# A change to a kernel

A Trainium2 kernel in raw Bass. Each change is traced through the code before it is run; then its result is given, and at the end why.

## The inputs

From the reference program:

~~~python
D_MODEL = 1024
BATCH = 1
SEQ = 1024
DEPTH = 2
DEC_BATCH = 8
DEC_SEQ = 8
PAST_LEN = 2048
PAGE_SIZE = 128
N_A = DEPTH // 2
N_B = DEPTH - N_A
D_RNN = D_MODEL
N_LRU_BLOCKS = 4
LRU_BW = D_RNN // N_LRU_BLOCKS
CONV_W = 4
C_GATE = 8.0
N_HEADS = 16
N_KV_HEADS = 4
HEAD_DIM = 64
GROUP = N_HEADS // N_KV_HEADS
WINDOW = 128
ATTN_BLOCK = WINDOW
N_BUCKETS = 32
MAX_DISTANCE = 128
D_FF = 3 * D_MODEL
FFN_CONV_W = 3
EPS = 1e-6
NEG_INF = -1e30
kernel_name = "yoco_rglru_swa_sink_convffn_step"
~~~

The reference program's inputs, by name, type and shape:

~~~text
x_prompt: float32 [1, 1024, 1024]
x_sample: float32 [8, 8, 1024]
state_lru_h: float32 [1, 8, 1024]
state_lru_conv: float32 [1, 8, 3, 1024]
state_ffn_conv: float32 [2, 8, 2, 3072]
cache_k_win: float32 [8, 128, 4, 64]
cache_v_win: float32 [8, 128, 4, 64]
a_norm: float32 [1, 1024]
a_w_in: float32 [1, 1024, 2048]
a_conv_w: float32 [1, 4, 1024]
a_conv_b: float32 [1, 1024]
a_gate_r_w: float32 [1, 4, 256, 256]
a_gate_r_b: float32 [1, 1024]
a_gate_i_w: float32 [1, 4, 256, 256]
a_gate_i_b: float32 [1, 1024]
a_lambda: float32 [1, 1024]
a_w_out: float32 [1, 1024, 1024]
kv_norm: float32 [1024]
w_kv: float32 [1024, 512]
b_kv: float32 [512]
k_norm: float32 [64]
b_norm: float32 [1, 1024]
w_q: float32 [1, 1024, 1024]
b_q: float32 [1, 1024]
q_norm: float32 [1, 64]
sinks: float32 [1, 16]
w_o: float32 [1, 1024, 1024]
b_o: float32 [1, 1024]
rel_bias: float32 [32, 16]
f_norm: float32 [2, 1024]
f_w_up: float32 [2, 1024, 6144]
f_conv_w: float32 [2, 3, 3072]
f_conv_b: float32 [2, 3072]
f_w_down: float32 [2, 3072, 1024]
~~~

## The kernel

This version passes the check below. Parts that the changes do not touch are left out, as marked.

~~~python
from contextlib import ExitStack
import numpy as np
import concourse.bass as bass
from concourse import mybir
P = 128
F32 = mybir.dt.float32
F32R = mybir.dt.float32r
ACT = mybir.ActivationFunctionType
ALU = mybir.AluOpType
AX_X = mybir.AxisListType.X
ds = bass.ds
D = 1024
SEQ = 1024
DEC_B = 8
DEC_T = 8
NS = DEC_B * DEC_T
T = SEQ + NS
KD = D // P
LRU_BLOCKS = 4
CONV_W = 4
D_FF = 3 * D
FT = D_FF // P
FFN_W = 3
HEADS = 16
KV_HEADS = 4
HD = 64
WIN = 128
# ... lines 28 to 35 left out
FB = 6
NFB = FT // FB
FV = 384
# ... lines 39 to 46 left out
(C_ANORM, C_CONVW, C_CONVB, C_RB, C_IB, C_LAM, C_KVN, C_BN, C_FN, C_BO, C_BQ, C_BKV, C_SCONV, C_SH) = \
# ... lines 48 to 50 left out
NPB = 4
# ... lines 52 to 60 left out
class Tally:
    def __init__(self, eng, sem):
        self.eng, self.sem, self.at = eng, sem, 0
    def mark(self, ins):
        ins.then_inc(self.sem, 1)
        self.at = self.at + 1
    def settle(self):
        self.eng.wait_ge(self.sem, self.at)
def wait(eng, sem, value):
    if not isinstance(value, int) or value > 0:
        eng.wait_ge(sem, value)
def build(nc, A):
    with ExitStack() as ctx:
        def sem(name):
            return ctx.enter_context(nc.semaphore(name))
        base = (nc.sbuf_base + 63) // 64 * 64
        top = [base]
        def at(name, shape, dt, offset):
            return nc.alloc_sbuf_tensor_at(name, shape, dt, offset=offset)
# ... lines 80 to 85 left out
        reg_a = top[0]
        sa = take("sa", [P, 2 * FB, T], F32R)
        reg_c = top[0]
        sc4 = take("sc4", [P, 4, T], F32R)
        reg_b = top[0]
        sb = take("sb", [P, 2 * FB, T], F32R)
        reg_end = top[0]
        raw = [take(f"raw{s}", [P, KD * P], F32) for s in range(2)]
        whi = [take(f"whi{s}", [P, KD * P], F32R) for s in range(2)]
        wlo = [take(f"wlo{s}", [P, KD * P], F32R) for s in range(2)]
        convin = take("convin", [P, 1120], F32)
        y = take("y", [P, T], F32)
# ... lines 98 to 103 stand in the diff
        fstash = take("fstash", [P, FT, 2 + 2 * DEC_B], F32)
        ident = take("ident", [P, P], F32)
        ones = take("ones", [P, P], F32)
        blockones = take("blockones", [P, P], F32)
        epst = take("epst", [P, 1], F32)
        hst = take("hst", [P, 2, 2 * TB], F32)
        qkn = take("qkn", [P, 2], F32)
        sp = take("sp", [P, 2, KD], F32)
        spt = take("spt", [P, 4, KD], F32)
        h0a = take("h0a", [P, 2, DEC_B], F32)
# ... lines 114 to 116 left out
        stat = take("stat", [P, 3, 4 * NPB], F32)
# ... lines 118 to 123 left out
        xchi = at("xchi", [P, 2, T], F32R, reg_b + KD * T * 4)
        xclo = at("xclo", [P, 2, T], F32R, reg_b + (KD + 2) * T * 4)
        xcf = at("xcf", [P, 4, T], F32, reg_b + KD * T * 4)
        sc4f = at("sc4f", [P, 4, T], F32, reg_c)
# ... lines 128 to 143 left out
        top[0] = reg_c
# ... lines 145 to 159 left out
        ps = ctx.enter_context(nc.psum_tensor("ps", [P, 8, 512], F32))
# ... lines 161 to 163 left out
        bank_ready = [sem(f"bank_ready{b}") for b in range(6)]
# ... lines 165 to 175 left out
        tr_ready = sem("tr_ready")
# ... lines 177 to 181 left out
        sq_added = sem("sq_added")
        stat_ready = sem("stat_ready")
        stat_sqrt = sem("stat_sqrt")
        xn_mult = sem("xn_mult")
        xn_hi = sem("xn_hi")
        xn_lo = sem("xn_lo")
        xn_lo_pool = sem("xn_lo_pool")
        xs_hi = sem("xs_hi")
        xs_lo = sem("xs_lo")
# ... lines 191 to 196 stand in the diff
        stash_done = sem("stash_done")
        gelu_done = sem("gelu_done")
        hhi_done = sem("hhi_done")
# ... lines 200 to 206 stand in the diff
        root_ready = sem("root_ready")
        scan_done = sem("scan_done")
        hlast_done = sem("hlast_done")
        z_ready = sem("z_ready")
        z_hi = sem("z_hi")
        z_lo = sem("z_lo")
# ... lines 213 to 258 left out
        strip_dram = nc.dram_tensor("strip", [HEADS * P * FV], F32, kind="Internal").ap()
        x_dram = nc.dram_tensor("x_spill", [P * KD * T], F32, kind="Internal").ap().rearrange("(p k t) -> p k t", p=P, k=KD)
        strip_in_sb = at("strip_in_sb", [BUCKETS + 1, FV + HEADS], F32, reg_v)
        ksq = at("ksq", [P, T], F32, reg_v + 4 * 960)
        strip_sb2 = at("strip_sb2", [HEADS, FV], F32, reg_v + 4 * (FV + HEADS))
        assert reg_v + NB * 256 * 4 <= reg_c and reg_v + 4 * 960 + T * 4 <= reg_c
        def chunk(c):
            return ds(CHUNKS[c][0], CHUNKS[c][1])
        def bank(b, c):
            return ps[:, b, 0:CHUNKS[c][1]]
        def sp_view(buf, hist):
            w = SEQ + hist
            return buf[:, 0:w], buf[:, w:w + DEC_B * (DEC_T + hist)].rearrange("p (b t) -> p b t", b=DEC_B)
        def gate_tiles(c, m):
# ... lines 273 to 284 stand in the diff
            return ap.rearrange("p (b c) -> p b c", c=KB)
        def requests(ap):
            return ap.rearrange("p (b t) -> p b t", b=DEC_B)
        def w_cols(w, col):
            return w.rearrange("(k p) n -> p k n", p=P)[:, :, ds(col, P)]
        setup = [("x", tt, half) for tt in range(9) for half in range(2)]
        setup += [(kind, half) for kind in "pf" for half in range(2)]
        SET_BANK = [0, 1, 2, 3, 4, 5] + [1, 2, 4, 5, 1, 2] + [1, 4, 2, 5, 2, 5] + [7, 7, 6, 7]
        SET_END = [6, 12, 18]
        NSET = len(setup)
        in_sums = hst[:, 0, 0:9]
        N_ROWS = 9
# ... lines 297 to 349 left out
        def job_out(job, bank_no):
# ... lines 351 to 357 left out
            _, tt, h = job
# ... lines 359 to 388 left out
        PT_BANK = (4, 5, 7)
# ... lines 390 to 395 left out
        def half_out(m):
            i, h = halves[m]
            bk, buf = PT_BANK[m % 3], pt_buffer(i)
# ... lines 399 to 443 left out
        def _(eng):
            def token_rows(tt):
                if tt < 8:
                    src, dst = A["x_prompt"][0, tt * P:(tt + 1) * P, :], xrows[:, tt, :]
                else:
                    src, dst = A["x_sample"].rearrange("b t d -> (b t) d"), xrows[0:NS, 8, :]
                eng.dma_start(dst, src).then_inc(rows_in[tt], 16)
            def parameter_rows():
# ... lines 452 to 456 left out
                for r, src in rows:
                    eng.dma_start(prow[r:r + src.shape[0], :], src).then_inc(prm_in, 16)
# ... lines 459 to 516 left out
            with nc.allow_non_contiguous_dma(reason="64 single elements each"):
                for e in range(2):
                    for i, name in enumerate(("q_norm", "k_norm")):
                        src = A[name][0, :] if name == "q_norm" else A[name]
# ... lines 521 to 525 left out
            with nc.allow_non_contiguous_dma(reason="a few single elements"):
                eng.dma_start(sinkb[:, :], bass.AP(A["sinks"].tensor, 0, [[0, P], [1, HEADS]])).then_inc(sink_in, 16)
                for r in range(4):
                    for j in range(4):
                        p0 = 32 * r + DEC_T * j
                        src = bass.AP(A["sinks"].tensor, j, [[0, DEC_T], [4, KV_HEADS], [1, 1]])
# ... lines 532 to 539 left out
            def ffn(layer, n0):
                up, down = A["f_w_up"][layer], A["f_w_down"][layer]
                with eng.Fori(0, NFB) as b:
# ... lines 543 to 545 left out
                    with eng.Fori(0, KD // 2) as i:
                        for s in range(2):
                            src = down.rearrange("(k p) n -> p k n", p=P)[:, ds(b * FB, FB), ds(i * 256 + s * P, P)]
# ... lines 549 to 573 left out
            def bias_rows():
# ... lines 575 to 578 left out
                for g in range(KV_HEADS):
                    for c0, k0, w in ((WIN, WIN, WIN), (0, 1, WIN - 1)):
                        src = bass.AP(strip_dram.tensor, WIN - 1 + k0 + 4 * g * P * FV,
                                      [[FV - 1, P], [P * FV, 4], [1, w]])
                        eng.dma_start(bias[:, 4 * g:4 * g + 4, c0:c0 + w], src).then_inc(bias_in[g], 16)
            def request_data():
                eng.wait_ge(bank_ready[5], N_O)
                eng.dma_start(cv[:, :, :], A["cache_v_win"].rearrange("r w h d -> w r (h d)")).then_inc(cv_in, 16)
                for r in range(4):
                    for j in range(4):
                        src = bass.AP(strip_dram.tensor, WIN + j * P * FV,
# ... lines 590 to 663 left out
        def _(pe):
            pe.wait_ge(const_ready, 4)
            def set_up(first, end):
                for m in range(first, end):
                    job, bk = setup[m], SET_BANK[m]
                    before_m = [i for i in range(m) if SET_BANK[i] == bk]
                    if before_m:
                        pe.wait_ge(tr_act if before_m[-1] % 2 == 0 else tr_dve, before_m[-1] // 2 + 1)
                    if job[0] == "p":
                        pe.wait_ge(prm_in, 16 * N_PRM)
                        for i in range(4):
                            k = 4 * job[1] + i
                            last = pe.transpose(ps[:, bk, i * NPROW:(i + 1) * NPROW], prow[:, k * P:(k + 1) * P],
                                                ident[NS:NS + NPROW, NS:NS + NPROW])
                    elif job[0] == "f":
                        pe.wait_ge(frm_in, 16 * N_FRM)
                        for i in range(12):
                            k = 12 * job[1] + i
                            last = pe.transpose(ps[:, bk, i * NFROW:(i + 1) * NFROW], frow[:, k * P:(k + 1) * P],
                                                ident[0:NFROW, 0:NFROW])
                    else:
                        _, tt, h = job
                        w = P if tt < 8 else NS
                        pe.wait_ge(rows_in[tt], 16)
                        for i in range(4):
                            k = 4 * h + i
                            last = pe.transpose(ps[:, bk, i * w:(i + 1) * w], xrows[0:w, tt, k * P:(k + 1) * P],
                                                ident[0:w, 0:w])
                    last.then_inc(tr_ready, 1)
# ... lines 693 to 712 left out
            def split_done(p, v=None):
                def before(c, k):
# ... lines 715 to 736 left out
            def normed(u):
                def before(c, k):
# ... lines 739 to 991 left out
            def scores(p):
                a, _, b = steps[2 * p]
# ... lines 994 to 1046 left out
            def values(p):
                a, _, b = steps[2 * p]
# ... lines 1049 to 1060 left out
                else:
                    pe.wait_ge(cache_gap, 2)
                    pe.wait_ge(vnew_in, 16 * DEC_B)
# ... lines 1064 to 1093 left out
            def out_step(k, pieces):
                pe.wait_ge(z_lo, Z_LO + k + 1)
                for s, c in pieces:
# ... lines 1097 to 1104 left out
                    if k == KD - 1:
                        last.then_inc(bank_ready[3 * s + c], 1)
# ... lines 1107 to 1146 left out
        def _(act):
            def set_up(first, end):
                for m in range(first, end, 2):
                    act.wait_ge(tr_ready, m + 1)
                    view, dst = job_out(setup[m], SET_BANK[m])
                    act.activation(dst, view, ACT.Copy).then_inc(tr_act, 1)
            def prep(n, s, cols, phase=""):
                act.wait_ge(raw_ready[s], raw_count_at(n, phase))
                wait(act, bank_ready[3 * s + 2], n)
                act.activation(whi[s][:, 0:cols], raw[s][:, 0:cols], ACT.Copy).then_inc(hi_ready[s], 1)
            def prep_gates(n, s):
                act.wait_ge(raw_ready[s], 16 * (n + 2))
                act.wait_ge(bank_ready[3 * s + 2], n)
                act.activation(whi[s][:, 0:4 * P], raw[s][:, 0:4 * P], ACT.Copy).then_inc(hi_ready[s], 2)
# ... lines 1161 to 1167 left out
            def norm_hi(u, chunks, m, between=None):
                for c in chunks:
                    for k in range(KD):
                        act.wait_ge(xn_mult, 24 * u + 8 * c + k + 1)
                        act.activation(m[0][k][:, chunk(c)], norm_buffer(u, 8 * c + k), ACT.Copy).then_inc(xn_hi, 1)
# ... lines 1173 to 1177 left out
            def row_squares(tt):
                w = P if tt < 8 else NS
                wait(act, sq_done, tt)
# ... lines 1181 to 1197 left out
            def first_chunk_in(k):
                if k in (1, 3, 5):
                    row_squares((k - 1) // 2 + 3)
                elif k in (2, 4, 6):
                    set_up(SET_END[0] + k - 2, SET_END[0] + k - 1)
# ... lines 1203 to 1206 left out
            def second_chunk_in(k):
                if k in (0, 2, 4):
                    row_squares(k // 2 + 6)
                elif k in (1, 3, 5):
                    set_up(SET_END[1] + k - 1, SET_END[1] + k)
                if k == 4:
                    row_roots(2)
# ... lines 1214 to 1224 stand in the diff
                    act.wait_ge(bank_ready[3 * s + c], n + 1)
                    lo, w = CHUNKS[c]
                    b = 3 * s + c
                    if c == 2:
                        act.activation(gs[:, :, hist:], requests(ps[:, b, SEQ - lo:w]), ACT.Copy)
                        w = SEQ - lo
                    act.activation(gp[:, hist + lo:hist + lo + w], ps[:, b, 0:w], ACT.Copy).then_inc(bank_free[b], 1)
            def lru_block(c, first=False, last=False):
# ... lines 1233 to 1245 stand in the diff
                        act.activation(split_a[0][k][:, chunk(ch)], z[:, k, chunk(ch)], ACT.Copy).then_inc(z_hi, 1)
                def branch(s, n, prepare):
                    for ch in range(3):
                        b = 3 * s + ch
                        act.wait_ge(bank_ready[b], n + 1)
                        apart()
                        act.activation(z[:, ds(2 * c + s, 1), chunk(ch)], bank(b, ch).rearrange("p (o t) -> p o t", o=1),
# ... lines 1253 to 1257 left out
                def tanh(m):
                    kt = 2 * c + m
                    act.activation(root_scratch(m, first, last), gate_tiles(c, m)[0], ACT.Tanh, scale=sp[:, 0, ds(kt, 1)])\
                       .then_inc(tanh_done, 1)
                wait(act, hlast_done, 2 * c)
                wait(act, z_ready, 2 * c)
# ... lines 1264 to 1272 stand in the diff
                    if both:
                        return ((0, 4 * c + 2 + m, C_RB), (1, 4 * c + 2 + m, C_IB))
                    return ((1, 4 * c + 1 + m, C_RB), (0, 4 * c + 2 + m, C_IB))
                for m in range(2):
                    kt = 2 * c + m
                    for i, (t, (s, n, col)) in enumerate(zip(gate_tiles(c, m), gate_places(m))):
                        for ch in range(3):
                            b = 3 * s + ch
                            apart()
                            act.wait_ge(bank_ready[b], n + 1)
                            act.activation(t[:, chunk(ch)], bank(b, ch), ACT.Sigmoid,
                                           bias=pcol[:, ds(kt, 1), col]).then_inc(bank_free[b], 1)
                            if m == 1 and ch == 1:
                                prep(n + 1, s, KD * P)
                        if both and i == 0:
                            act.wait_ge(bank_free[s * 3 + 2], n + 1)
                            tanh(m)
                act.wait_ge(bank_free[5], 4 * c + (4 if both else 3))
# ... lines 1291 to 1297 stand in the diff
                    kt, t = 2 * c + m, gate_tiles(c, m)[0]
                    apart()
                    act.wait_ge(tanh_done, kt + 1)
# ... lines 1301 to 1307 stand in the diff
            with act.Fori(1, LRU_BLOCKS - 1) as c:
                lru_block(c)
# ... lines 1310 to 1315 stand in the diff
                act.wait_ge(sq_added, sq_base(v) + 6 * i + 3 * s + c - 2)
                apart()
                act.activation(t1[:, chunk(c)].rearrange("p (o t) -> p o t", o=1),
                               x[:, ds(2 * i + s, 1), chunk(c)], ACT.Square).then_inc(sq_done, 1)
            def residual(n, i, v, gain, big, last_cols, phase, weights_first=False):
                for s in range(2):
# ... lines 1322 to 1353 left out
            def state_copy(layer, m):
                _, view, dst = state_jobs(layer)[m]
                act.wait_ge(fst_tr, STATE0[layer] + m + 1)
                act.activation(dst, view, ACT.Copy).then_inc(fst_cp, 1)
# ... lines 1358 to 1367 left out
            def end_copy(m):
                act.wait_ge(tr_ready, NSET + m + 1)
                view, dst = end_out(m)
                act.activation(dst, view, ACT.Copy).then_inc(tr_act, 1)
            def ffn(layer, n0, phase):
                hhi = (sa, sb)[layer]
                def block_(b, last):
                    nb = n0 + b * (FB + KD // 2)
                    def tile(j, next_cols):
# ... lines 1377 to 1379 left out
                        act.wait_ge(conv_done, 2 * (KD + f) + 2)
                        act.activation(y[:, :], y[:, :], ACT.Gelu_apprx_tanh).then_inc(gelu_done, 1)
                        for c in range(3):
                            act.wait_ge(bank_free[3 + c], n + 1)
                            apart()
                            act.activation(hhi[:, ds(j, 1), chunk(c)], y[:, chunk(c)].rearrange("p (o t) -> p o t", o=1),
                                           ACT.Copy).then_inc(hhi_done, 1)
# ... lines 1387 to 1419 left out
            act.wait_ge(stash_done, KD + FT)
            def token_root(i):
                act.wait_ge(hmean, means_at(i) + 1)
                act.activation(hst[:, i % 2, :], head_sums(i), ACT.Sqrt, bias=epst[:, 0:1]).then_inc(hroot, 1)
# ... lines 1424 to 1427 left out
            def prep_out(m):
                _, view, dst = prep_job_of(m)
# ... lines 1430 to 1434 left out
                act.activation(dst, view, ACT.Copy).then_inc(prep_cp, 1)
# ... lines 1436 to 1452 left out
            act.activation(strip_sb2[:, :], ps[0:HEADS, 7, 0:FV], ACT.Copy).then_inc(strip_cp, 1)
# ... lines 1454 to 1462 left out
            src = strip_sb2[:, :].rearrange("h (o v) -> h o v", o=1).broadcast_to([HEADS, P, FV])
            act.dma_start(strip_dram.rearrange("(h r v) -> h r v", h=HEADS, r=P), src).then_inc(strip_out, 16)
# ... lines 1465 to 1488 left out
            def query_out(t, c):
                n, b = N_Q + t // 2, 3 * (t % 2) + c
                act.wait_ge(bank_ready[b], n + 1)
                act.activation(qz[:, t, chunk(c)], bank(b, c), ACT.Identity, bias=pcol[:, t, C_BQ:C_BQ + 1])\
                   .then_inc(bank_free[b], 1)
            def query_squares(t):
# ... lines 1495 to 1497 left out
                act.activation(squares_of(2 + t)[:, 0:T], qz[:, t, :], ACT.Square).then_inc(hsq, 1)
# ... lines 1499 to 1517 left out
            def last_squares(c):
# ... lines 1519 to 1522 left out
                act.activation(convin[:, chunk(c)], qz[:, t, chunk(c)], ACT.Square).then_inc(hsq, 1)
# ... lines 1524 to 1528 left out
            def in_between(n):
# ... lines 1530 to 1532 left out
                elif n == 1:
                    act.wait_ge(hmean, means_at(KD + 2))
                    act.activation(hst[:, 1, :], head_sums(KD + 1), ACT.Copy).then_inc(hcopied, 1)
                elif n == 6:
                    act.wait_ge(hcopied, 1)
                    act.activation(hst[:, 1, :], hst[:, 1, :], ACT.Sqrt, bias=epst[:, 0:1]).then_inc(hroot, 1)
                elif n == 2 * NB + 1:
                    prep(N_O, 1, KD * P, "o")
                elif n >= NSTEP - 2:
                    act.wait_ge(o_copied, NB + 1)
                    k = n - (NSTEP - 2)
                    act.activation(split_o[0][k], qz[:, k, :], ACT.Copy).then_inc(z_hi, 1)
            def exps(i):
# ... lines 1546 to 1553 left out
                for j, w in enumerate(rows):
                    ins = act.activation(w, w, ACT.Exp, bias=st[:, 0, j:j + 1], scale=-1.0, accum_out=st[:, 1, j:j + 1])
                ins.then_inc(exp_done, 1)
            def copies(i):
                if i == 2:
                    act.wait_ge(hnorm, norms_at(KD))
                for m in halves_of(i):
                    if m % 2 == 0:
                        view, dst = half_out(m)
                        act.wait_ge(pt_ready, m + 1)
                        act.activation(dst, view, ACT.Copy).then_inc(pt_act, 1)
# ... lines 1565 to 1570 left out
            act.wait_ge(win_out, 16 * (3 + 2 * DEC_B))
            for k in range(KD // 2, KD):
                act.wait_ge(o_copied, NPAIR)
                act.activation(split_o[0][k], qz[:, k, :], ACT.Copy).then_inc(z_hi, 1)
# ... lines 1575 to 1582 left out
        def _(dve):
# ... lines 1584 to 1590 left out
            def set_up(first, end):
                for m in range(first + 1, end, 2):
                    dve.wait_ge(tr_ready, m + 1)
                    view, dst = job_out(setup[m], SET_BANK[m])
                    dve.tensor_copy(dst, view).then_inc(tr_dve, 1)
            def prep(n, s, cols):
                dve.wait_ge(hi_ready[s], n + 1)
                dve.tensor_tensor(wlo[s][:, 0:cols], raw[s][:, 0:cols], whi[s][:, 0:cols].bitcast(F32), ALU.subtract)\
                   .then_inc(lo_ready[s], 1)
            def prep_gates(n, s):
                dve.wait_ge(hi_ready[s], n + 2)
                dve.tensor_tensor(wlo[s][:, 0:4 * P], raw[s][:, 0:4 * P], whi[s][:, 0:4 * P].bitcast(F32), ALU.subtract)\
                   .then_inc(lo_ready[s], 2)
# ... lines 1604 to 1606 left out
            def norm(u, c, m, times, between=None):
                for j in range(KD + 1):
# ... lines 1609 to 1613 left out
                    if j >= 1:
                        k = j - 1
                        if k % 2 == 0:
                            dve.wait_ge(xn_mult, 24 * u + i)
                            dve.wait_ge(xn_hi, 24 * u + i)
                            dve.tensor_tensor(m[1][k][:, chunk(c)], norm_buffer(u, i - 1),
                                              m[0][k][:, chunk(c)].bitcast(F32), ALU.subtract).then_inc(xn_lo, 1)
                        if between:
                            between(k)
            def norm_in(c, between):
                dve.wait_ge(in_spread, c + 1)
                dve.wait_ge(tr_act, SET_END[c] // 2)
                dve.wait_ge(tr_dve, SET_END[c] // 2)
# ... lines 1627 to 1630 left out
            def row_inverse(c):
                dve.wait_ge(in_root, c + 1 + (c == 2))
                if c < 2:
                    dve.reciprocal(in_sums[:, 3 * c:3 * c + 3], in_sums[:, 3 * c:3 * c + 3]).then_inc(in_inv, 1)
                    return
                dve.reciprocal(in_sums[:, 6:8], in_sums[:, 6:8])
                dve.reciprocal(in_sums[0:NS, 8:9], in_sums[0:NS, 8:9]).then_inc(in_inv, 1)
# ... lines 1638 to 1650 left out
            def second_chunk_in(k):
                if k in (1, 3, 6):
                    m = SET_END[1] + 2 * (1, 3, 6).index(k)
                    set_up(m, m + 2)
                elif k == 5:
                    row_inverse(2)
            norm_in(0, first_chunk_in)
            norm_in(1, second_chunk_in)
            norm_in(2, None)
# ... lines 1660 to 1666 stand in the diff
            seq.mark(dve.tensor_scalar(spt[:, 2, :], lam, -1.0, 0.0, ALU.mult, ALU.max))
# ... lines 1668 to 1682 stand in the diff
                dve.wait_ge(hist_ready, hists)
                yp, ys = y[:, 0:SEQ], requests(y[:, SEQ:T])
                for i in range(taps):
                    t = taps - 1 - i
                    for o, g, m in ((yp, gp[:, t:t + SEQ], "p"), (ys, gs[:, :, t:t + DEC_T], "s")):
                        if i == 0:
                            ins = dve.tensor_scalar(o, g, w(t), b, ALU.mult, ALU.add)
                        else:
                            ins = dve.scalar_tensor_tensor(o, g, w(t), o, ALU.mult, ALU.add)
                        if i < taps - 1:
                            seq.mark(ins)
                        else:
                            ins.then_inc(conv_done, 1)
                    if i < taps - 1:
                        seq.settle()
            def lru_block(c, start, first=False, last=False):
                both = first or last
# ... lines 1700 to 1711 stand in the diff
                    prep_gates(4 * c + 2, 1)
                else:
                    prep(4 * c + 3, 1, KD * P)
# ... lines 1715 to 1723 stand in the diff
                    dve.scalar_tensor_tensor(yb, yb, 1.0, root_scratch(m, first, last), ALU.add, ALU.mult).then_inc(one_a2, 1)
                    first1 = requests(ta[:, SEQ:T])[:, :, 0]
                    h0 = pcol[:, ds(kt, 1), C_SH:C_SH + DEC_B].rearrange("p o b -> p (o b)")
                    seq.mark(dve.tensor_tensor(h0a[:, m, :], first1, h0, ALU.mult))
                    seq.settle()
                    seq.mark(dve.tensor_scalar(first1, first1, 0.0, None, ALU.mult))
                def scan(m):
# ... lines 1731 to 1752 stand in the diff
                gated(1)
                seq.settle()
                decay(0)
                decay(1)
                scan(0)
                if not last:
                    scan(1)
                    if not both:
                        prep(4 * c + 4, 1, KD * P)
                    return
                def mixed(m):
                    kt = 2 * c + m
                    dve.wait_ge(scan_done, kt + 1)
# ... lines 1766 to 1768 left out
                    dve.tensor_tensor(z[:, kt, :], z[:, kt, :], gate_tiles(c, m)[1], ALU.mult).then_inc(z_ready, 1)
                def low(k):
                    dve.wait_ge(z_hi, 3 * (KD - 2) + k - (KD - 2) + 1)
                    dve.tensor_tensor(split_a[1][k], z[:, k, :], split_a[0][k].bitcast(F32), ALU.subtract).then_inc(z_lo, 1)
# ... lines 1773 to 1784 left out
            def added(n, i, s, c, bias_col):
                b = 3 * s + c
                dve.wait_ge(bank_ready[b], n + 1)
                xt = x[:, ds(2 * i + s, 1), chunk(c)].rearrange("p o t -> p (o t)")
                if bias_col is None:
                    ins = dve.tensor_tensor(xt, bank(b, c), xt, ALU.add)
                else:
                    ins = dve.scalar_tensor_tensor(xt, bank(b, c), pcol[:, ds(2 * i + s, 1), bias_col], xt,
                                                   ALU.add, ALU.add)
                ins.then_inc(bank_free[b], 1)
            def residual(n, i, next_cols, bias_col=None, low=None):
                for s in range(2):
# ... lines 1797 to 1799 left out
                    if low:
# ... lines 1801 to 1805 left out
                        dve.scalar_tensor_tensor(flat[0], flat[1], pcol[:, ds(kt, 1), gain], flat[2].bitcast(F32),
                                                 ALU.mult, ALU.subtract).then_inc(xs_lo, 1)
# ... lines 1808 to 1834 left out
            def end_copy(m):
                dve.wait_ge(tr_ready, NSET + m + 1)
                view, dst = end_out(m)
                dve.tensor_copy(dst, view).then_inc(tr_dve, 1)
            def rescaled(n):
                gp, gs = sp_view(convin, FFN_W - 1)
                for c in range(3):
                    dve.wait_ge(bank_ready[c], n + 1)
# ... lines 1843 to 1849 left out
            def ffn(layer, n0):
                start = seq.at
                h = (sa, sb)[layer]
                def block_(b, low=None):
                    nb = n0 + b * (FB + KD // 2)
                    def tile(j, next_cols):
# ... lines 1856 to 1860 left out
                        dve.wait_ge(conv_done, 2 * (KD + g))
                        dve.wait_ge(stash_done, KD + g)
# ... lines 1863 to 1868 left out
                        for c in range(3):
                            dve.wait_ge(bank_ready[3 + c], n + 1)
                            dve.tensor_tensor(y[:, chunk(c)], bank(3 + c, c), y[:, chunk(c)], ALU.mult)\
                               .then_inc(bank_free[3 + c], 1)
                        for c in range(3):
# ... lines 1874 to 1877 left out
                            dve.tensor_tensor(lt, y[:, chunk(c)], ht, ALU.subtract).then_inc(hlo_done, 1)
# ... lines 1879 to 1907 left out
            def kv_out(m, s, c):
                b = 3 * s + c
                dve.wait_ge(bank_ready[b], N_KV + m + 1)
# ... lines 1911 to 1945 left out
            def head_norm(i):
# ... lines 1947 to 1951 left out
                dve.scalar_tensor_tensor(q, q, qkn[:, 0:1], root[:, 0:T], ALU.mult, ALU.mult).then_inc(hnorm, 1)
            dve.tensor_scalar(qkn[:, 0:1], qkn[:, 0:1], SCALE, None, ALU.mult).then_inc(k_gap, 1)
# ... lines 1954 to 1976 left out
            for t in range(KD - 1):
# ... lines 1978 to 1980 left out
                if t == KD - 3:
                    dve.wait_ge(prep_cp, N_CK)
                    for a in range(2):
                        ins = dve.memset(kct[:, a, :].rearrange("p (r w) -> p r w", w=WIN)[:, :, 0:1], 0.0)
                    ins.then_inc(cache_gap, 1)
            token_inverse(KD)
            def before_exp(i):
# ... lines 1988 to 2012 left out
                for j, (w, sc, bs) in enumerate(parts):
                    ins = dve.tensor_tensor_reduce(w, sc, bs, -1.0, 3.0e38, ALU.add, ALU.min, st[:, 0, j:j + 1])
                    if j == len(parts) // 2 - 1:
                        ins.then_inc(sc_read, 1)
                ins.then_inc(max_ready, 1)
            def after_exp(i):
# ... lines 2019 to 2022 left out
                dve.reciprocal(st[:, 2, 0:m], st[:, 1, 0:m]).then_inc(inv_ready, 1)
# ... lines 2024 to 2029 left out
            def take_out(p):
                a, _, b = steps[2 * p]
                dve.wait_ge(o_ready, p + 1)
                src = ps[:, 6, :]
                if b < NB:
                    dst = qz[:, 4 * a:4 * a + 4, b * WIN:(b + 1) * WIN]
                    dve.tensor_copy(dst, src.rearrange("p (j q) -> p j q", j=4)).then_inc(o_copied, 1)
# ... lines 2037 to 2040 left out
            def request_queries(a):
                src = qz[:, 4 * a:4 * a + 4, SEQ:T].rearrange("p j (r t) -> p r j t", r=DEC_B)
                dst = convin[:, 256 * a:256 * a + 256].rearrange("p (r j t) -> p r j t", r=DEC_B, j=4)
                dve.tensor_copy(dst, src).then_inc(qs_ready, 1)
            def in_between(n):
# ... lines 2046 to 2050 left out
                elif n == 9:
                    dve.wait_ge(bank_ready[5], N_O)
# ... lines 2053 to 2068 left out
            def low(k):
                dve.wait_ge(z_hi, Z_HI + k + 1)
                dve.tensor_tensor(split_o[1][k], qz[:, k, :], split_o[0][k].bitcast(F32), ALU.subtract).then_inc(z_lo, 1)
# ... lines 2072 to 2094 left out
        def _(pool):
# ... lines 2096 to 2100 left out
            def add(v, k, c):
                pool.wait_ge(sq_done, sq_base(v) + 3 * k + c + 1)
                pool.wait_ge(sq_added, sq_base(v) + 3 * k + c - 2)
                pool.tensor_tensor(t2[:, chunk(c)], t2[:, chunk(c)], t1[:, chunk(c)], ALU.add).then_inc(sq_added, 1)
            def norm_lo(u, c, m):
                for k in range(1, KD, 2):
                    pool.wait_ge(xn_mult, 24 * u + 8 * c + k + 1)
                    pool.wait_ge(xn_hi, 24 * u + 8 * c + k + 1)
                    pool.tensor_tensor(m[1][k][:, chunk(c)], norm_buffer(u, 8 * c + k),
                                       m[0][k][:, chunk(c)].bitcast(F32), ALU.subtract).then_inc(xn_lo_pool, 1)
# ... lines 2111 to 2113 left out
            def sum_squares(v):
                for c in range(3):
                    seq.mark(pool.memset(t2[:, chunk(c)], 0.0))
                seq.settle()
                with pool.Fori(0, KD - 1) as k:
                    for c in range(3):
                        add(v, k, c)
                for c in range(3):
                    add(v, KD - 1, c)
                if v == 2:
                    bias_table()
# ... lines 2125 to 2141 stand in the diff
                    .then_inc(stash_done, 1)
            def softplus():
                t, t2_, u = spt[:, 0, :], spt[:, 1, :], spt[:, 3, :]
                pool.wait_ge(sp_ready, 2)
                seq.mark(pool.tensor_tensor(t2_, t, t, ALU.mult))
                seq.settle()
                terms = 9
                seq.mark(pool.tensor_scalar(u, t2_, 1.0 / (2 * terms + 1), 1.0 / (2 * terms - 1), ALU.mult, ALU.add))
                seq.settle()
                for i in range(terms - 2, -1, -1):
                    seq.mark(pool.tensor_tensor(u, u, t2_, ALU.mult))
                    seq.settle()
                    seq.mark(pool.tensor_scalar(u, u, 1.0 / (2 * i + 1), None, ALU.add))
                    seq.settle()
                seq.mark(pool.tensor_tensor(u, u, t, ALU.mult))
                seq.settle()
                seq.mark(pool.tensor_scalar(u, u, 2.0, None, ALU.mult))
                seq.settle()
                seq.mark(pool.tensor_tensor(u, u, spt[:, 2, :], ALU.add))
# ... lines 2161 to 2175 stand in the diff
                    for ch in range(3):
                        for k in range(KD - 2):
                            pool.wait_ge(z_hi, (KD - 2) * ch + k + 1)
                            pool.tensor_tensor(split_a[1][k][:, chunk(ch)], z[:, k, chunk(ch)],
                                               split_a[0][k][:, chunk(ch)].bitcast(F32), ALU.subtract).then_inc(z_lo_pool, 1)
                for m in range(2):
# ... lines 2182 to 2188 stand in the diff
                            for b in range(3, 6):
                                pool.wait_ge(bank_free[b], 4 * c + 4)
                        zt = z[:, ds(kt, 1), :].rearrange("p o t -> p (o t)")
                        pool.tensor_tensor(zt, zt, h, ALU.mult).then_inc(z_ready, 1)
                    pool.tensor_copy(lstash[:, ds(kt, 1), 35:36], h[:, SEQ - 1:SEQ].rearrange("p (o t) -> p o t", o=1))
                    pool.tensor_copy(lstash[:, ds(kt, 1), 24:32].rearrange("p o b -> p (o b)"),
                                     requests(h[:, SEQ:T])[:, :, DEC_T - 1]).then_inc(hlast_done, 1)
            lru_block(0, first=True)
# ... lines 2197 to 2199 left out
            def ffn(layer):
                base = layer * FT
                with pool.Fori(0, FT) as f:
                    g = base + f
                    history(2, fcol[:, ds(f, 1), 20 * layer + F_S:20 * layer + F_S + 16], 2 * (KD + g), KD + g)
                    _, gs = sp_view(convin, 2)
                    gp, _ = sp_view(convin, 2)
                    pool.wait_ge(conv_done, 2 * (KD + g) + 2)
                    pool.tensor_copy(fstash[:, ds(f, 1), 0:2], gp[:, SEQ:SEQ + 2].rearrange("p (o w) -> p o w", o=1))
                    pool.tensor_copy(fstash[:, ds(f, 1), 2:18].rearrange("p o (b w) -> p (o b) w", b=DEC_B),
                                     gs[:, :, DEC_T:]).then_inc(stash_done, 1)
            pool.wait_ge(z_ready, KD)
            pool.wait_ge(hlast_done, KD)
# ... lines 2213 to 2221 left out
            for i in range(NSTEP):
# ... lines 2223 to 2233 left out
                pool.tensor_tensor(w, w, inv.broadcast_to([P, m, w.shape[2]]), ALU.mult).then_inc(p_ready, 1)
# ... lines 2235 to 2257 left out
def kernel(**inputs):
# ... lines 2259 to 2264 left out
    for name, a in [*inputs.items(), ("onehot", onehot_strip())]:
        a = _np.ascontiguousarray(a)
        arrays[f"in_{name}"] = a
        A[name] = nc.dram_tensor(f"in_{name}", a.shape, _mybir.dt.from_np(a.dtype), kind="ExternalInput").ap()
    for name, shape in _OUTS:
        A[name] = nc.dram_tensor(f"out_{name}", shape, _mybir.dt.float32, kind="ExternalOutput").ap()
# ... lines 2271 to 2273 left out
~~~

## The check

Each version is built for the chip and then run in the instruction-level simulator with its race detector on. The run must end, and the outputs must be finite and agree with the reference within bounds. A version can fail by a data race, a semaphore race, a deadlock, NaN or inf, wrong values, a read of memory that it has not written, or a refusal by the build. The simulator fills memory that was never written with NaN and refuses most reads of bytes that still belong to an earlier tile. The race detector takes semaphore waits and drains, with what follows from them, as order. Queue order serves between TensorE's matmuls and transposes, except in the row-tile case below; on another engine it does not order a compute instruction's write after an earlier compute instruction's read, whatever the distance. It also counts as data races, when nothing orders them, two engines on one PSUM bank and 32-partition quadrant, reads included; two matmuls from different row tiles of one tiling mode into one bank and quadrant; and two Pool instructions in which different Q7 cores both read or both write the same 16 partitions, the cores being counted from each operand's start partition. A wait on an engine's compute instruction covers its earlier compute instructions. Most reads of SBUF or PSUM bytes last written under another tensor's name are refused, padding included.

## Change 1, to the kernel above

~~~diff
--- before.py
+++ after.py
@@ -98,6 +98,7 @@
         rstd = take("rstd", [P, T], F32)
         t1 = take("t1", [P, T], F32)
         t2 = take("t2", [P, T], F32)
+        convin2 = at("convin2", [P, 1120], F32, top[0] - 2 * T * 4)
         pcol = take("pcol", [P, KD, NPROW + 4], F32)
         lstash = pcol[:, :, C_SCONV:C_SCONV + LROW]
         fcol = take("fcol", [P, FT, NFROW], F32)
@@ -191,6 +192,8 @@
         kv_biased = sem("kv_biased")
         sp_exp = sem("sp_exp")
         sp_ready = sem("sp_ready")
+        sp_part = sem("sp_part")
+        conv_zero = sem("conv_zero")
         sp_done = sem("sp_done")
         hist_ready = sem("hist_ready")
         conv_done = sem("conv_done")
@@ -200,7 +203,6 @@
         hlo_done = sem("hlo_done")
         xc_hi = sem("xc_hi")
         xc_lo = sem("xc_lo")
-        xc_again = sem("xc_again")
         tanh_done = sem("tanh_done")
         a_ready = sem("a_ready")
         one_a2 = sem("one_a2")
@@ -273,12 +275,11 @@
             if m == 0:
                 return t1[:, :], t2[:, :]
             if isinstance(c, int) and c == LRU_BLOCKS - 1:
-                return convin[:, 8:8 + T], rstd[:, :]
+                return convin[:, 8:8 + T], sc4f[:, 1, :]
             return tuple(z[:, ds(2 * c + 2 + i, 1), :].rearrange("p o t -> p (o t)") for i in range(2))
-        def block_input(m, first=False, last=False):
-            if m == 1:
-                return y[:, :]
-            return rstd[:, :] if first else sc4f[:, 1, :] if last else xcf[:, 0, :]
+        CONV_IN = (convin, convin2)
+        def block_input(m):
+            return (rstd, y)[m][:, :]
         def root_scratch(m, first=False, last=False):
             return z[:, KD - 2 + m, :] if first else sc4f[:, 3 - m, :] if last else xcf[:, 2 + m, :]
         def blocks(ap):
@@ -1214,11 +1215,8 @@
             norm_hi(0, [0], split_a, first_chunk_in)
             norm_hi(0, [1], split_a, second_chunk_in)
             norm_hi(0, [2], split_a, lambda k: set_up(SET_END[2], SET_END[2] + 1) if k == 3 else None)
-            act.wait_ge(sp_ready, 1)
-            act.activation(spt[:, 1, :], spt[:, 0, :], ACT.Exp, scale=-1.0).then_inc(sp_exp, 1)
-            set_up(SET_END[2] + 2, NSET)
-            def evac_conv(s, n, hist, convs, stashes):
-                gp, gs = sp_view(convin, hist)
+            def evac_conv(s, n, hist, convs, stashes, buf=convin):
+                gp, gs = sp_view(buf, hist)
                 wait(act, conv_done, convs)
                 wait(act, stash_done, stashes)
                 for c in range(3):
@@ -1233,13 +1231,24 @@
                 both = first or last
                 for s in range(2):
                     n, kt = 4 * c, 2 * c + s
-                    evac_conv(s, n, 3, 2 * kt, kt)
                     if s == 0 or both:
                         prep(n + 1, s, KD * P)
                     else:
                         prep_gates(n + 1, 1)
+                    if s == 1:
+                        wait(act, scan_done, 2 * c - 1)
+                        wait(act, hlast_done, 2 * c - 1)
+                    evac_conv(s, n, 3, 2 * kt - 2, kt - 1, CONV_IN[s])
+                    if first and s == 0:
+                        act.wait_ge(sp_ready, 1)
+                        act.activation(spt[:, 1, :], spt[:, 0, :], ACT.Exp, scale=-1.0).then_inc(sp_exp, 1)
+                if first:
+                    set_up(SET_END[2] + 2, NSET)
+                    act.wait_ge(tr_ready, NSET)
+                for s in range(2):
+                    kt = 2 * c + s
                     act.wait_ge(conv_done, 2 * kt + 2)
-                    act.activation(xchi[:, s, :], y[:, :], ACT.Copy).then_inc(xc_hi, 1)
+                    act.activation(xchi[:, s, :], block_input(s), ACT.Copy).then_inc(xc_hi, 1)
                 def highs(ch):
                     for k in range(KD - 2):
                         act.wait_ge(z_ready, k + 1)
@@ -1264,9 +1273,7 @@
                 branch(0, 4 * c + 1, lambda: prep_gates(4 * c + 2, 0))
                 if both:
                     branch(1, 4 * c + 1, lambda: prep_gates(4 * c + 2, 1))
-                if last:
-                    act.wait_ge(stash_done, KD)
-                    act.wait_ge(conv_done, 2 * KD)
+                act.wait_ge(stash_done, 2 * c + 2)
                 if both:
                     act.wait_ge(sp_done, 2)
                 def gate_places(m):
@@ -1291,7 +1298,6 @@
                 act.wait_ge(bank_free[2], 4 * c + 4)
                 if not both:
                     apart()
-                    act.wait_ge(xc_again, c + 1)
                     tanh(0)
                     tanh(1)
                 for m in range(2):
@@ -1301,7 +1307,7 @@
                     act.activation(t, t, ACT.Exp, scale=sp[:, 1, ds(kt, 1)]).then_inc(a_ready, 1)
                 for m in range(2):
                     act.wait_ge(one_a2, 2 * c + m + 1)
-                    act.activation(block_input(m, first, last), block_input(m, first, last), ACT.Sqrt).then_inc(root_ready, 1)
+                    act.activation(block_input(m), block_input(m), ACT.Sqrt).then_inc(root_ready, 1)
                 if not both:
                     branch(1, 4 * c + 3, lambda: prep(4 * c + 4, 1, KD * P))
             lru_block(0, first=True)
@@ -1310,6 +1316,7 @@
             lru_block(LRU_BLOCKS - 1, last=True)
             for k in range(KD - 2, KD):
                 act.wait_ge(z_ready, k + 1)
+                act.wait_ge(hlast_done, k + 1)
                 act.activation(split_a[0][k], z[:, k, :], ACT.Copy).then_inc(z_hi, 1)
             def squared(n, i, v, s, c):
                 act.wait_ge(bank_free[3 * s + c], n + 1)
@@ -1660,7 +1667,7 @@
             set_up(SET_END[2], SET_END[2] + 2)
             dve.wait_ge(xn_lo, lo_base(1))
             dve.wait_ge(xn_lo_pool, lo_base(1))
-            seq.mark(dve.memset(convin[:, 0:CONV_W - 1], 0.0))
+            dve.memset(convin[:, 0:CONV_W - 1], 0.0).then_inc(conv_zero, 1)
             dve.wait_ge(tr_act, SET_END[2] // 2 + 1)
             dve.wait_ge(tr_dve, SET_END[2] // 2 + 1)
             lam = pcol[:, :, C_LAM]
@@ -1668,15 +1675,15 @@
             seq.mark(dve.tensor_scalar(spt[:, 3, :], lam, 0.0, None, ALU.max))
             seq.settle()
             dve.tensor_tensor(spt[:, 0, :], spt[:, 2, :], spt[:, 3, :], ALU.add).then_inc(sp_ready, 1)
-            dve.wait_ge(sp_exp, 1)
-            seq.mark(dve.tensor_scalar(spt[:, 0, :], spt[:, 1, :], 2.0, None, ALU.add))
-            seq.settle()
-            seq.mark(dve.reciprocal(spt[:, 0, :], spt[:, 0, :]))
-            seq.settle()
-            dve.tensor_tensor(spt[:, 0, :], spt[:, 0, :], spt[:, 1, :], ALU.mult).then_inc(sp_ready, 1)
-            set_up(SET_END[2] + 2, NSET)
-            def conv(taps, hist, w, b, hists, free_banks, n, before):
-                gp, gs = sp_view(convin, hist)
+            def series_start():
+                dve.wait_ge(sp_exp, 1)
+                dve.tensor_scalar(spt[:, 0, :], spt[:, 1, :], 2.0, None, ALU.add).then_inc(sp_part, 1)
+                dve.wait_ge(sp_part, 1)
+                dve.reciprocal(spt[:, 0, :], spt[:, 0, :]).then_inc(sp_part, 1)
+                dve.wait_ge(sp_part, 2)
+                dve.tensor_tensor(spt[:, 0, :], spt[:, 0, :], spt[:, 1, :], ALU.mult).then_inc(sp_ready, 1)
+            def conv(taps, hist, w, b, hists, free_banks, n, before, buf=convin, y=y):
+                gp, gs = sp_view(buf, hist)
                 before()
                 for bk in free_banks:
                     dve.wait_ge(bank_free[bk], n + 1)
@@ -1700,12 +1707,19 @@
                 seq.at = start
                 for s in range(2):
                     n, kt = 4 * c, 2 * c + s
-                    wait(dve, xc_lo, kt)
+                    wait(dve, xc_lo, 2 * c)
                     conv(CONV_W, 3, lambda t: pcol[:, ds(kt, 1), C_CONVW + t], pcol[:, ds(kt, 1), C_CONVB], kt + 1,
                          (3 * s, 3 * s + 1, 3 * s + 2), n,
-                         lambda: prep(n + 1, s, KD * P) if s == 0 or both else prep_gates(n + 1, 1))
+                         lambda: prep(n + 1, s, KD * P) if s == 0 or both else prep_gates(n + 1, 1),
+                         CONV_IN[s], block_input(s))
+                    if first and s == 0:
+                        series_start()
+                if first:
+                    set_up(SET_END[2] + 2, NSET)
+                for s in range(2):
+                    kt = 2 * c + s
                     dve.wait_ge(xc_hi, kt + 1)
-                    dve.tensor_tensor(xclo[:, s, :], y[:, :], xchi[:, s, :].bitcast(F32), ALU.subtract)\
+                    dve.tensor_tensor(xclo[:, s, :], block_input(s), xchi[:, s, :].bitcast(F32), ALU.subtract)\
                        .then_inc(xc_lo, 1)
                 prep_gates(4 * c + 2, 0)
                 if both:
@@ -1715,9 +1729,9 @@
                 def gated(m):
                     dve.wait_ge(bank_free[5 if both else 2], 4 * c + 3 + m)
                     tb = gate_tiles(c, m)[1]
-                    seq.mark(dve.tensor_tensor(tb, tb, block_input(m, first, last), ALU.mult))
+                    seq.mark(dve.tensor_tensor(tb, tb, block_input(m), ALU.mult))
                 def decay(m):
-                    kt, ta, yb = 2 * c + m, gate_tiles(c, m)[0], block_input(m, first, last)
+                    kt, ta, yb = 2 * c + m, gate_tiles(c, m)[0], block_input(m)
                     dve.wait_ge(a_ready, kt + 1)
                     seq.mark(dve.tensor_tensor(yb, ta, ta, ALU.mult))
                     seq.settle()
@@ -1731,22 +1745,15 @@
                     kt, (ta, tb) = 2 * c + m, gate_tiles(c, m)
                     first2 = requests(tb[:, SEQ:T])[:, :, 0]
                     dve.wait_ge(root_ready, kt + 1)
-                    seq.mark(dve.tensor_tensor(tb, tb, block_input(m, first, last), ALU.mult))
+                    seq.mark(dve.tensor_tensor(tb, tb, block_input(m), ALU.mult))
                     seq.settle()
                     seq.mark(dve.tensor_tensor(first2, first2, h0a[:, m, :], ALU.add))
                     seq.settle()
                     dve.tensor_tensor_scan(tb, ta, tb, 0.0, ALU.mult, ALU.add).then_inc(scan_done, 1)
                 dve.wait_ge(xc_lo, 2 * c + 2)
-                if both:
-                    dve.wait_ge(bank_ready[5], 4 * c + 2)
-                else:
-                    dve.wait_ge(bank_ready[2], 4 * c + 4)
-                dve.tensor_tensor(block_input(0, first, last), xchi[:, 0, :].bitcast(F32), xclo[:, 0, :].bitcast(F32), ALU.add)\
-                   .then_inc(xc_again, 1)
+                gated(0)
                 if not both:
                     prep(4 * c + 4, 0, KD * P)
-                dve.wait_ge(xc_again, c + 1)
-                gated(0)
                 if both:
                     for s in range(2):
                         prep(4 * c + 4, s, KD * P)
@@ -2125,17 +2132,19 @@
             for c in range(3):
                 norm_lo(0, c, split_a)
             pool.wait_ge(sq_done, N_ROWS)
-            pool.memset(t2[:, 0:1], 0.0).then_inc(sq_added, N_ROWS)
+            pool.memset(stat[:, 0, 0:1], 0.0).then_inc(sq_added, N_ROWS)
             pool.wait_ge(tr_act, SET_END[2] // 2 + 1)
             pool.wait_ge(tr_dve, SET_END[2] // 2 + 1)
-            def history(hist, src, convs, stashes):
-                _, gs = sp_view(convin, hist)
+            def history(hist, src, convs, stashes, buf=convin):
+                gp, gs = sp_view(buf, hist)
                 wait(pool, conv_done, convs)
                 wait(pool, stash_done, stashes)
-                pool.tensor_copy(gs[:, :, 0:hist], src.rearrange("p o (b w) -> p (o b) w", b=DEC_B))\
-                    .then_inc(hist_ready, 1)
-            def new_state(hist, dst_p, dst_s, b, n):
-                gp, gs = sp_view(convin, hist)
+                ins = pool.tensor_copy(gs[:, :, 0:hist], src.rearrange("p o (b w) -> p (o b) w", b=DEC_B))
+                if buf is convin2:
+                    ins = pool.tensor_copy(gp[:, 0:hist], convin[:, 0:hist])
+                ins.then_inc(hist_ready, 1)
+            def new_state(hist, dst_p, dst_s, b, n, buf):
+                gp, gs = sp_view(buf, hist)
                 pool.wait_ge(bank_free[b], n + 1)
                 pool.tensor_copy(dst_p, gp[:, SEQ:SEQ + hist].rearrange("p (o w) -> p o w", o=1))
                 pool.tensor_copy(dst_s.rearrange("p o (b w) -> p (o b) w", b=DEC_B), gs[:, :, DEC_T:])\
@@ -2161,15 +2170,18 @@
                 seq.settle()
                 pool.tensor_scalar(sp[:, 0, :], u, C_GATE, None, ALU.mult).then_inc(sp_done, 1)
                 pool.tensor_scalar(sp[:, 1, :], u, -C_GATE, None, ALU.mult).then_inc(sp_done, 1)
-            def conv_history(kt):
-                history(3, pcol[:, ds(kt, 1), C_SCONV:C_SCONV + 24], 2 * kt, kt)
+            def conv_history(c, s):
+                kt = 2 * c + s
+                history(3, pcol[:, ds(kt, 1), C_SCONV:C_SCONV + 24], 2 * kt - 2, kt - 1, CONV_IN[s])
             def lru_block(c, first=False, last=False):
+                if first:
+                    pool.wait_ge(conv_zero, 1)
+                    conv_history(0, 0)
+                    conv_history(0, 1)
                 for s in range(2):
                     kt = 2 * c + s
-                    if first or s == 1:
-                        conv_history(kt)
                     pool.wait_ge(hist_ready, kt + 1)
-                    new_state(3, lstash[:, ds(kt, 1), 32:35], lstash[:, ds(kt, 1), 0:24], 3 * s + 2, 4 * c)
+                    new_state(3, lstash[:, ds(kt, 1), 32:35], lstash[:, ds(kt, 1), 0:24], 3 * s + 2, 4 * c, CONV_IN[s])
                 if first:
                     softplus()
                 if last:
@@ -2182,7 +2194,9 @@
                     kt = 2 * c + m
                     h = gate_tiles(c, m)[1]
                     if m == 1 and not last:
-                        conv_history(kt + 1)
+                        pool.wait_ge(hlast_done, kt)
+                        conv_history(c + 1, 0)
+                        conv_history(c + 1, 1)
                     pool.wait_ge(scan_done, kt + 1)
                     if not last:
                         if m == 1:
~~~

### Trace

1. Hunks in order, as facts.
 - Buffers: `convin2` is placed at `top[0] - 2 * T * 4`, over `t1` and the head of `t2`.
 - Semaphores: `sp_part` and `conv_zero` are added; `xc_again` goes.
 - `gate_tiles` (last block, m=1) takes `sc4f[:, 1, :]` in place of `rstd`; `block_input` is always `rstd` or `y`.
 - ACT: `prep` precedes `evac_conv`; waits on `scan_done` and `hlast_done` are added; Exp and the last set-up copy move; both `xchi` copies follow both evacuations; a `stash_done` wait stands before the gates; the `xc_again` wait goes; `hlast_done` guards the last two `split_a[0]` writes.
 - DVE: the memset signals `conv_zero`; the series moves behind the first convolution on `sp_part`; both convolutions precede both `xclo` writes; the rebuild of block input 0 goes.
 - Pool: the memset goes to `stat`; histories and new states take a buffer; both histories of the next block are made together.

2. Bytes. T = 1088, so `t1` is 4352 bytes, a multiple of 64. `convin2` is 4480 bytes and ends 128 bytes into `t2`. The prompt view is columns 0:1027 and the request view 1027:1115, so 27 columns of `t2` are used. No bytes past `t2` are touched, and no space is added.

3. Is every `convin2` byte that is read written under that name in each block? Pool writes the 3 history columns of each request and `gp[:, 0:hist]`; ACT writes the rest. `t1` and `t2` are rewritten whole by the Sigmoids before they are read. The zeros come from `convin[:, 0:hist]`, written before `conv_zero`; later evacuations start at column 3 and the last gate tile at column 8. Both Pool copies start at partition 0, and the increment on the second covers the first.

4. Block 0 entry. Could `convin2` hit a norm value still being read? DVE signals `conv_zero` after `xn_lo` and `xn_lo_pool`; these imply the ACT `xn_hi` copies. Pool also waits `sq_done`. ACT writes `convin2` after `bank_ready[3]`, which PE reaches through normed operands; that part of PE is left out, but the s=0 product needs all three chunks. The old `t2[:, 0:1]` memset would have shared bytes with the request view; it now goes to `stat`, next used far later in attention.

5. Counts for the two buffers.
 - kt=0: waits of -2 and -1 are skipped by `wait`. kt=1: 0 and 0 are skipped.
 - kt=2: `conv_done` 2 and `stash_done` 1 mean that convolution and stash 0 finished with `convin`.
 - kt=3: 4 and 2, the same for `convin2`.
 - kt=6: 10 and 5, convolution and stash 4. kt=7: 12 and 6.
 Each convolution gives two `conv_done`, so these match. `hist_ready` reaches 2 in block 0 and grows by 2 in each of blocks 0, 1 and 2, giving 8; the last block needs 8.

6. `convin2` against the gate tiles. In block c, Sigmoid overwrites `t1` and `t2` after `conv_done` 4c+4 and `act.wait_ge(stash_done, 2 * c + 2)`: convolution and Pool stash have both read. For c=3 this is 8, the old `KD`. In the other direction, block c=1 evacuates s=1 after `scan_done` 1 and `hlast_done` 1. The second is Pool's last read of `t2` for m=0, and covers its earlier multiply; the first covers the DVE scan and the marks before it. Pool's history write waits `hlast_done, kt` with kt=2c+1, the same event. For c=2 both need 3, which block 1 supplies. Closed.

7. State aliasing: `lstash[..., 0:24]` is the source of the history. Does `new_state` overwrite it before the copy has read it? `pool.wait_ge(hist_ready, kt + 1)` stands between. For kt=1 it is 2, and kt=1's copy is the second increment.

8. `rstd` and `y` as inputs. A convolution in block c+1 writes `rstd`; the last DVE read in scan(0) was marked and settled, ACT's Sqrt preceded `root_ready`, and ACT's `xchi` copy preceded `xc_hi`. `wait(dve, xc_lo, 2 * c)` covers the subtractions. `gated(0)` reads the convolution's result, a DVE read after a DVE write, which the Trainium skill's Vector engine page says the drain does not make safe. The chain `conv_done`, ACT copy, `xc_hi` gives the wait. `decay` writes only after `seq.settle()`.

9. Removed `xc_again`. It guarded the DVE rebuild's read of `xclo` against ACT's `tanh` in a middle block, and on DVE it ordered `gated(0)` after the rebuild; the rebuild is gone. `tanh` in a middle block writes `xcf[:, 2 + m, :]` over `xclo`; ACT has seen `bank_ready` for every gate product, s=0 up to 4c+4 and s=1 up to 4c+3, so PE has finished reading. The next `xclo` write follows `xc_hi`, and ACT had waited on `one_a2`. The removed DVE `bank_ready` wait protected only the rebuild.

10. Counters in `seq`. The removed marks sat before block 0, and `series_start` inside block 0 uses `sp_part`, so marks per block stay 12 + 2 + 6 + 4 = 24. How `start` is formed is left out. `sp_part` waits 1 and 2 order the in-place chain. ACT's Exp reads `spt[:, 0, :]` before DVE rewrites it after `sp_exp`.

11. Set-up jobs 20 and 21. SET_BANK gives banks 6 and 7. DVE copies 21 after both convolutions, so a convolution no longer implies `tr_ready` 22. ACT's `xchi` write might land on rows still being transposed, but `act.wait_ge(tr_ready, NSET)` stands before it, and DVE's own wait precedes `xclo`. ACT reads bank 6 and DVE bank 7, so there is no bank conflict. The PE transposes need only `tr_dve` 10 from the earlier copy.

12. Deadlock. ACT's early `prep(n + 1, s)` needs `bank_ready[3s+2]` at 4c+1; PE gives it from earlier frees. Evacuation s=0 needs only past events. DVE convolution 0 needs `hi_ready[0]` 4c+2, the evacuation and the history; then `sp_exp`, which ACT gives right after that evacuation. Could ACT stall on `sp_ready` 1? DVE raised it before the block. The `stash_done` wait needs Pool past `bank_free[5]` 4c+1, already given, and past `scan_done` 2c, which ACT waits for indirectly anyway. In a middle block `gated(0)` before `prep(4c+4, 0)` needs `bank_free[2]` 4c+3 from the m=0 Sigmoid, not from that prep. No cycle.

13. Last block, h in `sc4f[:, 1, :]`. It is written by Sigmoid after `bank_ready[3..5]` 4c+4, later than branch product 4c+2 that the old rebuild waited for. It is read by `gated(1)`, scan(1), `mixed(1)` and Pool's hlast. Does a `split_a` tile 6 or 7 lie there? The lists are left out. ACT's write of `split_a[0][7]` waits `z_ready` 8 and `hlast_done` 8, which covers both engines' reads; its write of k=6 waits only for 7 and 7, which would be early if that tile were `sc4[:, 1]`. The printed lines do not decide this. Pool's hlast in the last block needs `z_hi` up to 18, raised by `highs` for the first six tiles rather than by the two tail copies, so the new wait adds no printed cycle.

14. Names and calls. `conv(..., buf=convin, y=y)` takes AP or tensor; `new_state` gains a buffer and only `lru_block` uses it; the FFN keeps the default `convin`. Pool waits `z_ready` 8 and `hlast_done` 8 before the FFN history rewrites `convin`.

15. Weighing. The riskiest new access is ACT and Pool writing `convin2` over `t1` and `t2` while the previous block's m=0 state may still be read. `wait(act, hlast_done, 2 * c - 1)` and `pool.wait_ge(hlast_done, kt)` close it; the reverse direction is closed by `conv_done` 4c+4 and `stash_done` 2c+2. What remains is the unseen place of `split_a` tiles 6 and 7 in `sc4`. No printed line yields a fault, so the forecast is that the version passes, with a data race in the last block as the next likeliest result.

Verdict before the run: it passes the check (chance of passing: 82 in 100).

### Result

The version passed the check. It also gave the right result on a Trainium2 chip.

## Why change 1 passed

A near version failed with a data race:

~~~text
RaceCondition: Single-core race (core 0)
WRITE(xclo_83) without proper synchronization with prior op READ(frow_87) which is PE instruction #248, but this WRITE is only synchronized with PE instructions through #246.
Prior Instruction I-972 :  PE Matmult out=[dt.float32@ps_set+3624:[[4096, 128], [1, 40]]] in=[dt.float32@ident_68_set:[[128, 40], [1, 40]], dt.float32@frow_87_set+1664:[[3072, 40], [1, 128]]] start_tensor_calc=True stop_tensor_calc=True is_transpose=True tile_size=(64, 128) tile_position=(0, 0) 
[cut]
~~~

From that version to this one:

~~~diff
--- before.py
+++ after.py
@@ -194,4 +194,5 @@
         sp_ready = sem("sp_ready")
         sp_part = sem("sp_part")
+        conv_zero = sem("conv_zero")
         sp_done = sem("sp_done")
         hist_ready = sem("hist_ready")
@@ -1244,4 +1245,5 @@
                 if first:
                     set_up(SET_END[2] + 2, NSET)
+                    act.wait_ge(tr_ready, NSET)
                 for s in range(2):
                     kt = 2 * c + s
@@ -1666,5 +1668,5 @@
             dve.wait_ge(xn_lo, lo_base(1))
             dve.wait_ge(xn_lo_pool, lo_base(1))
-            seq.mark(dve.memset(convin[:, 0:CONV_W - 1], 0.0))
+            dve.memset(convin[:, 0:CONV_W - 1], 0.0).then_inc(conv_zero, 1)
             dve.wait_ge(tr_act, SET_END[2] // 2 + 1)
             dve.wait_ge(tr_dve, SET_END[2] // 2 + 1)
@@ -1713,4 +1715,6 @@
                     if first and s == 0:
                         series_start()
+                if first:
+                    set_up(SET_END[2] + 2, NSET)
                 for s in range(2):
                     kt = 2 * c + s
@@ -1718,6 +1722,4 @@
                     dve.tensor_tensor(xclo[:, s, :], block_input(s), xchi[:, s, :].bitcast(F32), ALU.subtract)\
                        .then_inc(xc_lo, 1)
-                if first:
-                    set_up(SET_END[2] + 2, NSET)
                 prep_gates(4 * c + 2, 0)
                 if both:
@@ -2138,8 +2140,8 @@
                 wait(pool, conv_done, convs)
                 wait(pool, stash_done, stashes)
+                ins = pool.tensor_copy(gs[:, :, 0:hist], src.rearrange("p o (b w) -> p (o b) w", b=DEC_B))
                 if buf is convin2:
-                    pool.memset(gp[:, 0:hist], 0.0)
-                pool.tensor_copy(gs[:, :, 0:hist], src.rearrange("p o (b w) -> p (o b) w", b=DEC_B))\
-                    .then_inc(hist_ready, 1)
+                    ins = pool.tensor_copy(gp[:, 0:hist], convin[:, 0:hist])
+                ins.then_inc(hist_ready, 1)
             def new_state(hist, dst_p, dst_s, b, n, buf):
                 gp, gs = sp_view(buf, hist)
@@ -2174,4 +2176,5 @@
             def lru_block(c, first=False, last=False):
                 if first:
+                    pool.wait_ge(conv_zero, 1)
                     conv_history(0, 0)
                     conv_history(0, 1)
~~~

The easiest break was the last set-up transpose. Earlier, DVE finished `set_up(SET_END[2] + 2, NSET)` before the LRU block. Now it follows both convolutions, so a convolution no longer implies that PE has read `frow`. Job 21 is `("f", 1)` in bank 7. DVE's own `dve.wait_ge(tr_ready, m + 1)` with m = 21 waits for 22, and the call stands before the loop that writes `xclo`. On ACT, whose own copy is job 20 and waits only for 21, `act.wait_ge(tr_ready, NSET)` stands before the `xchi` writes.

The near version called DVE's `set_up` after the `xclo` writes and lacked the ACT wait. The message fits: output 3624 is 7 * 512 + 40, bank 7 with i = 1, and `frow` offset 1664 is 13 * 128, so k = 13. That makes #248 the second transpose of job 21, and #246 the last of job 20. DVE's order came through `xc_hi`, from an ACT that had waited for `tr_ready` 21. An early `xchi` write in that version is a likely second race; the message does not name it.

The deciding rule comes from the check and the message: a write needs a wait that covers the other engine's earlier read. The wait for 22 covers all of job 21.

The trace in hindsight. The forecast was right. Step 11 decided it: it asked whether the `xchi` write could land on rows still being transposed, and closed this with the ACT wait and DVE's own wait before `xclo`. Recounted, `tr_dve` 10, `tr_ready` 22, 27 shared columns and 24 marks all hold. 

Step 15 ranked the `convin2` reuse as riskier than the hazard the near version really met. Step 13 rested on the unseen `split_a` list; the simulator pass reports no race there. Step 4 rested on left-out PE lines, and step 10 on the left-out `start`.

To carry over. When a set-up copy moves past other work, look for writes that relied on its wait for another engine's reads, and check on each writing engine that the wait reaches the last reading job, not the one before it.
